# A change to a kernel

A Trainium2 kernel in raw Bass. Each change is traced through the code before it is run; then its result is given, and at the end why.

## The inputs

From the reference program:

~~~python
D_MODEL = 1024
BATCH = 1
SEQ = 512
DEPTH = 2
DEC_BATCH = 8
DEC_SEQ = 1
PAST_LEN = 1024
PAGE_SIZE = 128
DN_HEADS = 4
DN_DK = 128
DN_DV = 128
DN_CONV = 4
DN_CHUNK = 64
DA_HEADS = 4
DA_DH = 64
DA_DV = 2 * DA_DH
FFN_DIM = ((8 * D_MODEL // 3 + 127) // 128) * 128
PLE_DIM = 256
Q_BLOCK = 128
RMS_EPS = 1e-6
DN_QK = DN_HEADS * DN_DK
DN_V = DN_HEADS * DN_DV
DN_CONV_CH = 2 * DN_QK + DN_V
DA_QK = DA_HEADS * 2 * DA_DH
DA_V = DA_HEADS * DA_DV
IN_WIDTHS = (DN_CONV_CH, DN_V, DN_HEADS, DN_HEADS, DA_QK, DA_QK, DA_V, D_MODEL, D_MODEL)
D_IN = DN_CONV_CH + DN_V + 2 * DN_HEADS + 2 * DA_QK + DA_V + 2 * D_MODEL
kernel_name = "hybrid_deltanet_diffattn_macaron_step"
~~~

The reference program's inputs, by name, type and shape:

~~~text
x_prompt: float32 [1, 512, 1024]
x_sample: float32 [8, 1, 1024]
cache_k: float32 [2, 80, 128, 4, 128]
cache_v: float32 [2, 80, 128, 4, 128]
state_delta: float32 [2, 8, 4, 128, 128]
state_conv: float32 [2, 8, 3, 1536]
page_table: int32 [8, 8]
p_prompt: float32 [2, 1, 512, 256]
p_sample: float32 [2, 8, 1, 256]
norm_ffn1: float32 [2, 1024]
ffn1_w1: float32 [2, 1024, 2816]
ffn1_w3: float32 [2, 1024, 2816]
ffn1_w2: float32 [2, 2816, 1024]
norm_mix: float32 [2, 1024]
w_in: float32 [2, 1024, 5640]
dn_conv_w: float32 [2, 4, 1536]
dn_a_log: float32 [2, 4]
dn_dt_bias: float32 [2, 4]
dn_norm: float32 [2, 128]
da_lambda_q1: float32 [2, 64]
da_lambda_k1: float32 [2, 64]
da_lambda_q2: float32 [2, 64]
da_lambda_k2: float32 [2, 64]
da_norm: float32 [2, 128]
w_a: float32 [2, 512, 1024]
w_b: float32 [2, 512, 1024]
w_o: float32 [2, 1024, 1024]
norm_ffn2: float32 [2, 1024]
ffn2_w1: float32 [2, 1024, 2816]
ffn2_w3: float32 [2, 1024, 2816]
ffn2_w2: float32 [2, 2816, 1024]
norm_ple: float32 [2, 1024]
w_ple_gate: float32 [2, 1024, 1024]
w_ple: float32 [2, 256, 1024]
norm_final: float32 [1024]
~~~

## The kernel

This version passes the check below. Parts that the changes do not touch are left out, as marked.

~~~python
import math
from contextlib import ExitStack
import numpy as np
import concourse.bass as bass
from concourse import mybir
ALU = mybir.AluOpType
ACT = mybir.ActivationFunctionType
AXX = mybir.AxisListType.X
F32 = mybir.dt.float32
R32 = mybir.dt.float32r
I32 = mybir.dt.int32
P = 128
# ... lines 13 to 106 left out
        self.sem, self.steps, self.iters, self.bias, self.count = sem, steps, iters, bias, 0
    def at(self, step, layer, i=0):
        n = len(self.steps)
        return layer * (self.iters * n) + i * n + (self.bias + self.steps.index(step) + 1)
# ... lines 111 to 117 left out
def hybrid_trunk(nc, A, O):
    ctx = ExitStack()
    with ctx:
        base = [(nc.sbuf_base + 31) // 32 * 32]
        def at(name, shape, dt, offset):
            return nc.alloc_sbuf_tensor_at(name, shape, dt, offset=offset)
# ... lines 124 to 220 left out
        S, Sd, vn = hr.sb("S", [P, 2, H, P]), hr.sb("Sd", [P, H, P]), hr.sb("vn", [P, 2, 2 * P])
# ... lines 222 to 252 left out
        ps = ctx.enter_context(nc.psum_tensor("ps", [P, 8, 512], F32))
# ... lines 254 to 257 left out
            return ctx.enter_context(nc.semaphore(name))
        NE = 102
        NH = 32
        FREE = 2
        raw_ready = [sem("raw_ready0"), sem("raw_ready1")]
        hi_done = sem("hi_done")
        split_done = sem("split_done")
        block_done = sem("block_done")
        half_done = sem("half_done")
        half_evac = sem("half_evac")
        evac = sem("evac")
        hh_ready = sem("hh_ready")
        h_ready = sem("h_ready")
        h_free = sem("h_free")
        ple_half, pg_ready, sg_ready, x_ready6 = (sem(n) for n in ("ple_half", "pg_ready", "sg_ready", "x_ready6"))
        sq_ready = sem("sq_ready")
        acc_ready = sem("acc_ready")
        sum_ready = sem("sum_ready")
        rt_ready = sem("rt_ready")
        a_done = sem("a_done")
        hl_done, hg_done = sem("hl_done"), sem("hg_done")
        ta_ready, silu_done = sem("ta_ready"), sem("silu_done")
        g_ready, gh_done, gl_done = sem("g_ready"), sem("gh_done"), sem("gl_done")
        outs = sem("outs")
        passed = {n: sem(f"passed_{n}") for n in ("sp", "pe", "dve", "act", "pool")}
        NORMS = 4
        def stand(eng, name):
            eng.sem_inc(passed[name], 1)
        def pair(b):
            return ps[:, b:b + 2, 0:HT]
        def halves(t):
            return t.rearrange("p (a c) -> p a c", a=2)
        def track(name, steps, iters=1, bias=0):
            return Track(sem(name), steps.split(), iters, bias)
        levels = range(1, LV)
        PAGES_HELD = [s * NPAGE + h * 4 + g for h in range(2) for s in range(NSEQ) if h or s > 3 for g in range(4)]
        VALUES = (1, 1, 1, 2, 1, 0, 1, 2, 1, 0, 1, 2, 0, 0, 0, 1, 1, 1)
        loads, late_loads, par_load = sem("loads"), sem("late_loads"), sem("par_load")
        first_hi, first_lo = sem("first_hi"), sem("first_lo")
        x_load = [sem(f"x_load{n}") for n in range(4)]
        start_dve, start_act = sem("start_dve"), sem("start_act")
        y_ready = sem("y_ready")
        half_product, half_evac2, half_gate, half_x, half_sq, half_sum, half_root = (
            sem(n) for n in ("half_product", "half_evac2", "half_gate", "half_x", "half_sq", "half_sum", "half_root"))
        cv_ready = sem("cv_ready")
        cv_done = sem("cv_done")
        cm_load, ba_load, sc_load = sem("cm_load"), sem("ba_load"), sem("sc_load")
        tail_out, s_out, kv_out = (sem(n) for n in ("tail_out", "s_out", "kv_out"))
        st_out = [sem("st_out0"), sem("st_out1")]
        st_load, p_load = [sem("st_load0"), sem("st_load1")], sem("p_load")
        k_load = [sem(f"k_load{n}") for n in range(4)]
        t_pe = track("t_pe", "ba tok gcum sab")
        t_dve = track("t_dve", "csam ba bt ax g kdx sexp sab")
        t_act = track("t_act", "csam w beta softplus decays asam")
        l_act = track("l_act", "sq0 sq1 rt0 rt1", 4)
        l_pe = track("l_pe", "sum0 sum1", 4)
        l_dve = track("l_dve", "n0 n1", 4)
        def per(steps, *of):
            return " ".join(f"{n}{g}" for g in of for n in steps.split())
        lv = " ".join(f"w{l}0 w{l}1 t{l}0 u{l}0 t{l}1 u{l}1" for l in levels[:-1])
        d_pe = track("d_pe", "e0 qk0 x00 x01 kt0 vt0 kt1 vt1 e1 qk1 x10 kt2 vt2 x11 kt3 vt3 u00 t00 u01 t01 "
                     + lv + " w50 w51 u50 u51 kc0 kc1 vn0 ds0 " + " ".join(f"vn{n}" + (f" o{n // 2 - 1}" if n % 2 == 0 else "") + f" ds{n}" for n in range(1, 8)) + " o3")
        d_dve = track("d_dve", "z0 lb0 at0 nt0 qd00 z1 qd01 ke0 kd0 ke1 kd1 lb1 at1 nt1 qd10 qd11 ke2 kd2 ke3 kd3 t00 t01 "
                      + " ".join(f"t{l}0 t{l}1" for l in levels[:-1]) + " kc0 kc1 " + " ".join(f"vn{n} s{n} sd{n}" for n in range(7)) + " vn7 s7")
        d_act = track("d_act", "l0 x00 x01 vt0 vt1 l1 x10 x11 vt2 vt3 u00 u01 "
                      + " ".join(f"w{l}0 w{l}1 u{l}0 u{l}1" for l in levels) + " o0 o1 o2 o3")
        d_pool = track("d_pool", " ".join(f"m{l}0 m{l}1" for l in range(LV)))
        s_pe = track("s_pe", " ".join(f"q{b} r{b} t{b} o{b}0 o{b}1 o{b}2 o{b}3" for b in range(2)))
        s_dve = track("s_dve", "cols " + " ".join(f"z{b} q{b} u{b} x{b} m{b} o{b}0 o{b}1 o{b}2 o{b}3" for b in range(2)))
        s_pool = track("s_pool", "a0 a1")
        q_pe = track("q_pe", "k0 k1 own " + " ".join(f"k{j}" for j in range(2, 16)) + " p " + " ".join(f"v{j}" for j in range(16)) + " so")
        q_dve = track("q_dve", "qz own k0 max c pz o")
        q_act = track("q_act", "exp os")
        q_pool = track("q_pool", "qz pz")
        NI = 4 * H
        def item(i):
# ... lines 334 to 342 stand in the diff
        n_pe = track("n_pe", " ".join(f"sum{k}" for k in range(8)))
        n_dve = track("n_dve", " ".join(f"y{k} yl{k}" for k in range(8)))
        g_act = track("g_act", " ".join(f"s{n}" for n in range(8)) + " h0 h1 h2 h3")
        g_dve = track("g_dve", "m0 l0 m1 l1 m2 l2 m3 l3")
        p_act = track("p_act", "hi")
        p_dve = track("p_dve", "lo")
        e_act = track("e_act", "s", 4)
        e_dve = track("e_dve", "x", 4)
        block = ctx.enter_context(nc.Block())
        def page_index(sp_, n):
            return sp_.value_load(pages[0:1, n:n + 1], min_val=0, max_val=A["cache_v"].shape[1] - 1)
        def cache_pages(sp_, cache, L, t, known):
            s, half = (t % NSEQ, t // NSEQ) if t < 16 else ((t - 16) // 2, t % 2)
            for g in range(4):
                n = s * NPAGE + half * 4 + g
                pg = known[n] if n in known else page_index(sp_, n)
                sp_.dma_start(kb[t % 4][:, g, :], cache[L, bass.ds(pg, 1)].rearrange("o p c -> p (o c)")
                              ).then_inc(k_load[t % 4], 16)
        def cache_ready(eng, L, t):
            eng.wait_ge(k_load[t % 4], (L * 8 + t // 4 + 1) * 64)
        @block.sync
        def _(sp_):
            def load(L, n, p, src, cols=2048):
                sp_.wait_ge(split_done, L * NB + (n + 1))
                half = cols // 2
                for a0 in (0, half):
                    sp_.dma_start(raw[:, p, a0:a0 + half], src[:, a0:a0 + half]).then_inc(raw_ready[p], 16)
            def dyn(w, L, i):
                return w[L, bass.ds(i, 1)].rearrange("o p c -> p (o c)")
            def ffn(L, nb, up, down, first=0):
                with sp_.Fori(first, KF // 2) as i:
                    for p in range(2):
                        load(L, nb + 2 * i + p, p, dyn(up, L, 2 * i + p))
                with sp_.Fori(0, KD) as i:
                    for hf in range(2):
                        load(L, nb + KF + 2 * i + hf, hf, dyn(down, L, 2 * i + hf), cols=11 * P)
            def seq(L, n0, n1):
                for n in range(n0, n1):
                    load(L, n, n % 2, A["w_in"][L, n - B_IN])
            def state_load(L, b):
                sp_.dma_start(st[b][:, :, :], A["state_delta"][L, 4 * b:4 * b + 4].rearrange("s h k v -> k s h v")
                              ).then_inc(st_load[b], 16)
            def state_store(L, b):
                sp_.wait_ge(s_dve.sem, s_dve.at(f"o{b}3", L))
                sp_.dma_start(O["delta_sample"][L, 4 * b:4 * b + 4].rearrange("s h k v -> k s h v"), st[b][:, :, :]
                              ).then_inc(st_out[b], 16)
            def x_in(n):
                sp_.dma_start(X[:, 2 * n:2 * n + 2, :], A["x"][:, 2 * n:2 * n + 2, :]).then_inc(x_load[n], 16)
            load(0, 0, 0, A["ffn1_up"][0, 0])
            sp_.dma_start(par[:, :], A["par"][:, 0:G_LAM]).then_inc(par_load, 16)
            x_in(0)
            for n in range(1, 4):
                x_in(n)
            sp_.dma_start(CC[:, :], A["const_core"]).then_inc(loads, 16)
            load(0, 1, 1, A["ffn1_up"][0, 1])
            sp_.dma_start(lrow[:, :], A["par"][:, G_LAM:NG]).then_inc(late_loads, 16)
            sp_.dma_start(pages[:, :], A["page_table"].rearrange("(o s) g -> o (s g)", o=1)).then_inc(late_loads, 16)
            for L in range(DEPTH):
                ffn(L, 0, A["ffn1_up"], A["ffn1_down"], first=1)
                seq(L, B_IN, B_IN + 2)
                sp_.wait_ge(evac, L * NE + (FREE + 30))
                sp_.dma_start(CM[:, :], A["const_mix"]).then_inc(cm_load, 16)
                sp_.dma_start(scin[:, :, :], A["state_conv"][L]).then_inc(sc_load, 16)
                sp_.dma_start(wba[:, :, :], A["w_ba"][L]).then_inc(ba_load, 16)
                seq(L, B_IN + 2, B_IN + 10)
                sp_.wait_ge(t_dve.sem, t_dve.at("csam", L))
                sp_.wait_ge(sc_load, L * 16 + 16)
                sp_.dma_start(O["conv_tail"][L], rawtail[:, :, :]).then_inc(tail_out, 16)
                sp_.dma_start(O["conv_old"][L], scin[:, :, 8:24]).then_inc(tail_out, 16)
                if L == 0:
                    sp_.wait_ge(late_loads, 32)
                known = {}
                for n in range(4):
                    seq(L, B_IN + 10 + n, B_IN + 11 + n)
                    known.update((m, page_index(sp_, m)) for m in PAGES_HELD[n * len(PAGES_HELD) // 4:(n + 1) * len(PAGES_HELD) // 4])
                sp_.wait_ge(evac, L * NE + 42 + FREE)
# ... lines 419 to 442 left out
                sp_.wait_ge(d_dve.sem, d_dve.at("s7", L))
# ... lines 444 to 446 left out
                sp_.wait_ge(a_pe.sem, a_pe.at("at33", L))
                load(L, B_GATE + 1, 1, A["w_gate"][L, 1])
                sp_.wait_ge(a_pe.sem, a_pe.at("out3", L))
# ... lines 450 to 500 left out
        def _(pe):
# ... lines 502 to 593 left out
            for L in range(DEPTH):
# ... lines 595 to 624 left out
                nc.tensor.matmul(ps[0:NSEQ, 6, 64:72], BA[:, SEQ:T], CC[:, C_FOLD:C_FOLD + 2 * H], start=True, stop=True
                                 ).then_inc(t_pe.on("tok", L), 1)
# ... lines 627 to 647 left out
                def decay(G):
                    pe.wait_ge(d_dve.sem, d_dve.at(f"z{G}", L))
# ... lines 650 to 654 left out
                def grams(G):
                    if G:
                        pe.wait_ge(d_dve.sem, d_dve.at("nt0", L))
# ... lines 658 to 674 left out
                def tokens(p):
# ... lines 676 to 678 left out
                    else:
                        pe.wait_ge(d_dve.sem, d_dve.at(f"kd{p - 2}", L))
                        pe.wait_ge(d_act.sem, d_act.at(f"vt{p - 2}", L))
                    for v in range(2):
# ... lines 683 to 686 left out
                        last.then_inc(d_pe.on(f"vt{p}" if v else f"kt{p}", L), 1)
# ... lines 688 to 694 left out
                def invert_first(G):
                    pe.wait_ge(d_pool.sem, d_pool.at(f"m0{G}", L))
                    if G:
                        pe.wait_ge(d_dve.sem, d_dve.at("kd3", L))
                        pe.wait_ge(d_act.sem, d_act.at("vt2", L))
                    else:
                        pe.wait_ge(d_act.sem, d_act.at("x11", L))
                        pe.wait_ge(d_dve.sem, d_dve.at("nt1", L))
# ... lines 703 to 706 left out
                def invert_low(l, G):
                    pe.wait_ge(d_pool.sem, d_pool.at(f"m{l}{G}", L))
                    pe.wait_ge(d_dve.sem, d_dve.at(f"t{l - 1}{G}", L))
# ... lines 710 to 759 left out
                def key(t):
# ... lines 761 to 764 left out
                    elif s == 0:
                        pe.wait_ge(q_dve.sem, q_dve.at("qz", L))
                        pe.wait_ge(d_dve.sem, d_dve.at("nt1", L))
# ... lines 768 to 772 left out
                def probs():
                    pe.wait_ge(q_dve.sem, q_dve.at("c", L))
                    pe.wait_ge(d_dve.sem, d_dve.at("kc0", L))
# ... lines 776 to 778 left out
                def value(j):
                    s, half = j // 2, j % 2
                    cache_ready(pe, L, 16 + j)
                    if j == 0:
                        pe.wait_ge(q_dve.sem, q_dve.at("pz", L))
                        pe.wait_ge(s_dve.sem, s_dve.at("o13", L))
                    for g in range(4):
                        last = nc.tensor.matmul(ps[32 * g:32 * g + 32, 3, :], Pz[:, 4 * half + g, 32 * s:32 * s + 32], kb[j % 4][:, g, :],
                                                start=j == 0, stop=j == 15)
                    last.then_inc(q_pe.on(f"v{j}", L), 1)
                def sample_out():
                    pe.wait_ge(q_act.sem, q_act.at("os", L))
                    for h in range(H):
                        last = nc.tensor.matmul(ps[:, 3, h * NSEQ:(h + 1) * NSEQ], Osb[:, h * P:(h + 1) * P],
                                                CM[:, M_SEL + h * NSEQ:M_SEL + (h + 1) * NSEQ], start=True, stop=True)
                    last.then_inc(q_pe.on("so", L), 1)
                def att_tok(h):
                    if h:
                        pe.wait_ge(a_act.sem, a_act.at(f"at{h - 1}3", L))
                    else:
                        pe.wait_ge(q_dve.sem, q_dve.at("max", L))
                    for t in range(4):
                        last = tr(ps[:, 6, t * P:(t + 1) * P], U[:, U_V + h, t * P:(t + 1) * P])
                    last.then_inc(a_pe.on(f"vt{h}", L), 1)
                def att_scores(h, q):
                    n = (q + 1) * P
                    if h or q:
                        pe.wait_ge(a_dve.sem, a_dve.at(f"max{h}{q - 1}" if q else f"max{h - 1}3", L))
                    else:
                        pe.wait_ge(d_dve.sem, d_dve.at("kc0", L))
                    for m in range(2):
                        r = slice(HD * m, HD * (m + 1))
                        last = nc.tensor.matmul(ps[:, 4 + m, 0:n], U[r, U_Q + h, q * P:(q + 1) * P], U[r, U_K + h, 0:n],
                                                start=True, stop=True)
                    last.then_inc(a_pe.on(f"score{h}{q}", L), 1)
                def att_tr(h, q):
                    pe.wait_ge(a_dve.sem, a_dve.at(f"attn{h}{q}", L))
                    pe.wait_ge(a_act.sem, a_act.at(f"at{h}{q - 1}" if q else f"vt{h}", L))
                    for t in range(q + 1):
                        last = tr(ps[:, 6, t * P:(t + 1) * P], sc[:, q % 2, 0, t * P:(t + 1) * P])
                    last.then_inc(a_pe.on(f"at{h}{q}", L), 1)
                def att_out(h):
                    pe.wait_ge(a_act.sem, a_act.at(f"at{h}3", L))
                    if h:
                        pe.wait_ge(a_act.sem, a_act.at(f"out{h - 1}", L))
                    else:
                        pe.wait_ge(q_dve.sem, q_dve.at("pz", L))
                    for t in range(4):
                        last = nc.tensor.matmul(ps[:, 7, t * P:SEQ], vtok[:, h % 2, t * P:(t + 1) * P], aT[:, t, t * P:SEQ],
                                                start=t == 0, stop=t == 3)
                    last.then_inc(a_pe.on(f"out{h}", L), 1)
                def scan_new(n):
                    G, x = n // 4, n % 4
                    if n:
                        pe.wait_ge(d_dve.sem, d_dve.at(f"s{n - 1}", L))
                    else:
                        pe.wait_ge(d_dve.sem, d_dve.at("kc1", L))
                        pe.wait_ge(d_act.sem, d_act.at("u51", L))
                    for a in range(2):
                        for h in (2 * a, 2 * a + 1):
                            b = part(h % 2)
                            last = nc.tensor.matmul(ps[b, 0, wide(0, h)], Ui[b, G, cell(x, h)], Vt[b, n // 2, wide(n % 2, h)],
                                                    start=True, stop=n == 0)
                        if n:
                            for h in (2 * a, 2 * a + 1):
                                last = nc.tensor.matmul(ps[part(h % 2), 0, wide(0, h)], U[:, 4 + h, CH * n:CH * (n + 1)],
                                                        S[:, n % 2, turn(h), :], start=False, stop=True)
                    last.then_inc(d_pe.on(f"vn{n}", L), 1)
                def scan_state(n):
                    pe.wait_ge(d_dve.sem, d_dve.at(f"vn{n}", L))
                    if n % 2 == 0 and n:
                        pe.wait_ge(d_act.sem, d_act.at(f"o{n // 2 - 1}", L))
                    for h in range(H):
                        b = part(h % 2)
                        last = nc.tensor.matmul(ps[:, 1 + h % 2, wide(0, h)], Kd[b, n // 2, wide(n % 2, h)], vn[b, n % 2, wide(0, h)],
                                                start=True, stop=True)
# ... lines 855 to 860 stand in the diff
                        if n:
                            for h in (2 * a, 2 * a + 1):
                                nc.tensor.matmul(out(h), S[:, n % 2, turn(h), :], U[:, h, CH * n:CH * (n + 1)], start=True, stop=False)
                        for h in (2 * a, 2 * a + 1):
                            b = part(h % 2)
                            last = nc.tensor.matmul(out(h), vn[b, n % 2, wide(0, h)], attnT[b, G, cell(x, h)], start=n == 0, stop=True)
                    if y:
                        last.then_inc(d_pe.on(f"o{n // 2}", L), 1)
                decay(0)
                grams(0)
                expand(0, 0)
                block_low(L, 51, 43, 7)
                expand(0, 1)
                tokens(0)
                tokens(1)
                decay(1)
                grams(1)
                expand(1, 0)
                tokens(2)
                expand(1, 1)
                tokens(3)
                key(0)
                invert_first(0)
                key(1)
                own_score()
                state_read(0)
                key(2)
                invert_first(1)
                state_back(0)
                key(3)
                for l in levels:
                    invert_low(l, 0)
                    if l < LV - 1:
                        key(3 * l + 1)
                    else:
                        state_outer(1, 1)
                    if l == 2:
                        state_outer(0, 2)
                    elif l == 3:
                        state_read(1)
                    invert_low(l, 1)
                    if l == 1:
                        state_turn(0)
                    elif l == 4:
                        state_turn(1)
                    if l < LV - 1:
                        key(3 * l + 2)
                    if l == 1:
                        state_outer(0, 0)
                    invert(l, 0)
                    if l == 1:
                        state_outer(0, 1)
                    elif l == 2:
                        state_outer(0, 3)
                    elif l == 3:
                        state_back(1)
                    elif l == 4:
                        state_outer(1, 0)
                    else:
                        state_outer(1, 2)
                    if l < LV - 1:
                        key(3 * l + 3)
                    invert(l, 1)
                kcd(0)
                kcd(1)
                att_tok(0)
# ... lines 927 to 932 stand in the diff
                        att_tr(*divmod(i - 2, 4))
                    if i < NI:
                        if i % 2:
                            scan_state(i // 2)
                        else:
                            scan_new(i // 2)
                    if i > 1 and i % 2 == 0 and i <= NI:
                        scan_out(i // 2 - 1)
# ... lines 941 to 947 stand in the diff
                sample_out()
                pe.wait_ge(d_dve.sem, d_dve.at("s7", L))
                pe.wait_ge(d_act.sem, d_act.at("o3", L))
                def head_sum(k):
                    pe.wait_ge(n_act.sem, n_act.at(f"sq{k}", L))
                    if k > 1:
                        pe.wait_ge(n_act.sem, n_act.at(f"rt{k - 2}", L))
                    else:
                        pe.wait_ge(a_act.sem, a_act.at("out3", L))
                    for c in range(2):
                        last = nc.tensor.matmul(ps[:, 4 + 2 * (k % 2) + c, 0:HT], ones, tb[:, k % 2, c * HT:(c + 1) * HT],
                                                start=True, stop=True)
                    last.then_inc(n_pe.on(f"sum{k}", L), 1)
                def gate_mid(j):
                    head_sum(j)
                    if j == 0:
                        pe.wait_ge(q_dve.sem, q_dve.at("o", L))
                for j in range(8):
                    block_low(L, B_GATE + j, 44 + j, 8 + j, mid=lambda: gate_mid(j))
                pe.wait_ge(n_dve.sem, n_dve.at("yl3", L))
                pe.wait_ge(evac, L * NE + (52 + FREE))
                for t, (i, j) in enumerate(AB):
                    n = B_GATE + 8 + i
                    if j == 0:
                        split_ready(L, n)
                    elif i == 0:
                        pe.wait_ge(n_dve.sem, n_dve.at("yl7", L))
                    banks_ready(L, 52 + t)
                    product(n % 2, 256, 4, 2, Yh, Yl, 4 * (t % 2), k0=4 * j, at=1024 * j, done=block_done if j else a_done)
                for i in range(4):
                    block8(L, B_O + i, 60 + i, i % 2, None, rh=Mh, rl=Ml,
                           before=(lambda k: pe.wait_ge(g_dve.sem, g_dve.at(f"l{k // 2}", L))) if i == 0 else None)
                ffn(L, B_UP2, 64, 2, 1)
                pe.wait_ge(p_dve.sem, p_dve.at("lo", L))
                stand(pe, "pe")
                for i in range(4):
                    if i % 2 == 0:
                        split_ready(L, B_PLE + i // 2)
                    banks_ready(L, 94 + i)
                    product(i // 2, 512, 2, 2, PTh, PTl, 4 * (i % 2), at=256 * (i % 2), done=block_done if i % 2 else a_done)
                def ple_sum(k):
                    if k == 5:
                        banks_ready(L, 99)
                        norm_sum(L, 3)
                for i in range(4):
                    split_ready(L, B_PLE + 2 + i)
                    banks_ready(L, 98 + i)
                    if i == 1:
                        pe.wait_ge(rt_ready, L * NORMS + 4)
                    if i < 3:
                        product(i % 2, 256, KD, 2, Hh, Hl, 4 * (i % 2), before=None if i else ple_sum)
                    else:
                        product(1, 256, KD, 1, Hh, Hl, 4, done=ple_half)
                        if L + 1 < DEPTH:
                            product(1, 256, KD, 1, Hh, Hl, 6, at=P, each=h_free)
            for c in range(2):
                for k in range(KD):
                    o = k * 256 + P
                    h, l = whi[:, 1, o:o + P], wlo[:, 1, o:o + P]
                    for n, (w, x) in enumerate(((h, Hh), (h, Hl), (l, Hh))):
                        last = nc.tensor.matmul(ps[:, 6 + c, 0:HT], w, x[:, k, c * HT:(c + 1) * HT],
                                                start=k == 0 and n == 0, stop=k == KD - 1 and n == 2)
                last.then_inc(half_product, 1)
            for c in range(2):
                pe.wait_ge(half_evac2, c + 1)
                pe.wait_ge(acc_ready, DEPTH * NH - 1)
                nc.tensor.matmul(ps[:, 6 + c, 0:HT], ones, acc[:, c * HT:(c + 1) * HT], start=True, stop=False)
                pe.wait_ge(half_sq, c + 1)
                nc.tensor.matmul(ps[:, 6 + c, 0:HT], ones, ta[:, 1, c * HT:(c + 1) * HT], start=False, stop=True
                                 ).then_inc(half_sum, 1)
        def split_chunk_act(act, L, nj, m, par, ready):
            ready()
            act.wait_ge(h_ready, L * NH + KD * nj + m + 1)
            nc.scalar.activation(ta[:, par, :], Xc(m), ACT.Square).then_inc(sq_ready, 1)
            nc.scalar.activation(col(Hh, m), Xc(m), ACT.Copy, scale=gain(L, nj, m)).then_inc(hh_ready, 1)
        def split_chunk_dve(dve, L, nj, m, par):
# ... lines 1024 to 1038 left out
        def _(act):
# ... lines 1040 to 1095 left out
            for L in range(DEPTH):
# ... lines 1097 to 1152 left out
                def decay(G):
                    act.wait_ge(d_pe.sem, d_pe.at(f"e{G}", L))
                    if G:
                        act.wait_ge(d_dve.sem, d_dve.at("nt0", L))
# ... lines 1157 to 1159 left out
                def expand(G, b):
                    act.wait_ge(d_pe.sem, d_pe.at(f"x{G}{b}", L))
                    if G or b:
                        act.wait_ge(d_dve.sem, d_dve.at("qd00" if b and not G else f"qd{G}0" if b else "qd01", L))
                    A_(Eb[:, :], ps[:, 7, :], ACT.Exp).then_inc(d_act.on(f"x{G}{b}", L), 1)
                def values(p):
                    act.wait_ge(d_pe.sem, d_pe.at(f"vt{p}", L))
                    A_(Vt[:, p, :], ps[:, 1 + 2 * (p % 2), :], ACT.Copy).then_inc(d_act.on(f"vt{p}", L), 1)
# ... lines 1168 to 1176 left out
                def att_tok(h):
                    act.wait_ge(a_pe.sem, a_pe.at(f"vt{h}", L))
                    if h > 1:
                        act.wait_ge(a_pe.sem, a_pe.at(f"out{h - 2}", L))
                    A_(vtok[:, h % 2, :], ps[:, 6, :], ACT.Copy).then_inc(a_act.on(f"vt{h}", L), 1)
                def att_exp(h, q):
                    n = (q + 1) * P
                    act.wait_ge(a_dve.sem, a_dve.at(f"max{h}{q}", L))
# ... lines 1185 to 1188 left out
                def att_tr(h, q):
                    act.wait_ge(a_pe.sem, a_pe.at(f"at{h}{q}", L))
                    A_(aT[:, 0:q + 1, q * P:(q + 1) * P], ps[:, 6, 0:(q + 1) * P].rearrange("p (t c) -> p t c", c=P), ACT.Copy
                       ).then_inc(a_act.on(f"at{h}{q}", L), 1)
                def att_out(h):
                    act.wait_ge(a_pe.sem, a_pe.at(f"out{h}", L))
# ... lines 1195 to 1225 left out
                for i in range(NI + 2):
                    if i >= 6 and i % 4 == 2:
                        att_out((i - 6) // 4)
                    if i > 1:
                        att_tr(*divmod(i - 2, 4))
                    if i > 1 and i % 4 == 0:
                        scan_out(i // 4 - 1)
                    if i < NI:
                        if i > 1 and i % 4 == 1:
                            att_tok(i // 4)
                        att_exp(*divmod(i, 4))
                        if i in (9, 11, 13):
                            normal((i - 9) // 2)
                    elif i == NI:
# ... lines 1240 to 1338 left out
        def _(pool):
# ... lines 1340 to 1355 left out
            for L in range(DEPTH):
# ... lines 1357 to 1361 left out
                def mask(l, G):
# ... lines 1363 to 1365 left out
                    else:
                        pool.wait_ge(d_dve.sem, d_dve.at(f"nt{G}", L))
# ... lines 1368 to 1389 left out
                for h in range(H):
                    if h > 1:
                        pool.wait_ge(a_dve.sem, a_dve.at(f"max{h - 2}3", L))
                    elif h == 0:
                        pool.wait_ge(d_dve.sem, d_dve.at("kc1", L))
# ... lines 1395 to 1398 left out
        def _(dve):
# ... lines 1400 to 1476 left out
            for L in range(DEPTH):
# ... lines 1478 to 1539 left out
                dve.wait_ge(t_pe.sem, t_pe.at("tok", L))
# ... lines 1541 to 1578 left out
                def spread(G):
# ... lines 1580 to 1582 left out
                    TT(z, inner(g), rows(M_UPC), ALU.mult).then_inc(d_dve.on(f"z{G}", L), 1)
                def decays(G):
# ... lines 1585 to 1587 left out
                    TT(flat(Lb[:, :]), flat(Lx[:, :]), inner(negb[:, 2 * G:2 * G + 2, :]), ALU.mult).then_inc(d_dve.on(f"lb{G}", L), 1)
                    dve.wait_ge(d_pe.sem, d_pe.at(f"qk{G}", L))
                    gram = ps[:, 5:7, :].rearrange("p y (z a c) -> p (y z) a c", a=2, c=CH)
                    TT(flat(attnT[:, G, :]), flat(Lx[:, :]), gram[:, :, 0], ALU.mult).then_inc(d_dve.on(f"at{G}", L), 1)
                    dve.drain()
                    TT(flat(NT[:, G, :]), flat(Lb[:, :]), gram[:, :, 1], ALU.mult).then_inc(d_dve.on(f"nt{G}", L), 1)
                def queries(G, b):
                    dve.wait_ge(d_act.sem, d_act.at(f"x{G}{b}", L))
                    q = U[:, b:4:2, 256 * G:256 * (G + 1)].rearrange("p a (x c) -> p a x c", x=4)
                    TT(q, q, grid(Eb[:, :]), ALU.mult).then_inc(d_dve.on(f"qd{G}{b}", L), 1)
                def keys(p):
                    dve.wait_ge(d_pe.sem, d_pe.at(f"kt{p}", L))
                    k = bank4(2 * (p % 2))
                    TT(Ke[:, p, :].rearrange("p (h c) -> p h c", h=H), k, col4(egn[:, p, :]), ALU.mult).then_inc(d_dve.on(f"ke{p}", L), 1)
                    TT(Kd[:, p, :].rearrange("p (h c) -> p h c", h=H), k, col4(ekd[:, p, :]), ALU.mult).then_inc(d_dve.on(f"kd{p}", L), 1)
                def level(l, G):
                    dve.wait_ge(d_pe.sem, d_pe.at(f"t{l}{G}", L))
                    V.tensor_copy(Tm[:, G, :], ps[:, TB[G], :]).then_inc(d_dve.on(f"t{l}{G}", L), 1)
                def kcd(G):
# ... lines 1607 to 1610 left out
                    last.then_inc(d_dve.on(f"kc{G}", L), 1)
# ... lines 1612 to 1700 left out
                def att_max(h, q):
                    n = (q + 1) * P
                    dve.wait_ge(a_pe.sem, a_pe.at(f"score{h}{q}", L))
                    if q > 1:
                        dve.wait_ge(a_pe.sem, a_pe.at(f"at{h}{q - 2}", L))
                    elif h:
                        dve.wait_ge(a_pe.sem, a_pe.at(f"at{h - 1}{q + 2}", L))
                    if q == 0:
                        dve.wait_ge(a_pool.sem, a_pool.at(f"b{h}", L))
                    for m in range(2):
                        V.tensor_tensor_reduce(out=sc[:, q % 2, m, 0:n], in0=bias[h % 2][:, SEQ - n:SEQ], in1=ps[:, 4 + m, 0:n],
                                               scale=1.0, scalar=NEG, op0=ALU.add, op1=ALU.max, accum_out=mx[:, q % 2, m:m + 1])
                    dve.drain()
                    V.tensor_scalar(nm[:, q % 2, :], mx[:, q % 2, :], -SCALE, None, ALU.mult).then_inc(a_dve.on(f"max{h}{q}", L), 1)
                def att_probs(h, q):
                    n, j = (q + 1) * P, q % 2
                    dve.wait_ge(a_act.sem, a_act.at(f"exp{h}{q}", L))
                    V.reciprocal(rc[:, j, :], sm[:, j, :])
                    dve.drain()
                    TT(rc[:, j, 1:2], rc[:, j, 1:2], nlam[:, :], ALU.mult)
                    V.tensor_scalar(sc[:, j, 0, 0:n], sc[:, j, 0, 0:n], rc[:, j, 0:1], None, ALU.mult)
                    dve.drain()
                    V.scalar_tensor_tensor(out=sc[:, j, 0, 0:n], in0=sc[:, j, 1, 0:n], scalar=rc[:, j, 1:2], in1=sc[:, j, 0, 0:n],
                                           op0=ALU.mult, op1=ALU.add).then_inc(a_dve.on(f"attn{h}{q}", L), 1)
                def scan_new(n):
                    dve.wait_ge(d_pe.sem, d_pe.at(f"vn{n}", L))
                    b = beta[:, n // 2, 2 * (n % 2):2 * (n % 2) + 2]
                    TT(vn[:, n % 2, :].rearrange("p (a c) -> p a c", a=2), ps[:, 0, 0:256].rearrange("p (a c) -> p a c", a=2), col4(b), ALU.mult
                       ).then_inc(d_dve.on(f"vn{n}", L), 1)
                def scan_state(n):
                    dve.wait_ge(d_pe.sem, d_pe.at(f"ds{n}", L))
                    ds = ps[:, 1:3, 0:256].rearrange("p r (a c) -> p r a c", a=2)
                    new = (Sfin[:, :, :] if n == 7 else S[:, (n + 1) % 2, :, :]).rearrange("p (r a) c -> p r a c", r=2)
                    sd = Sd[:, :, :].rearrange("p (r a) c -> p r a c", r=2)
                    if n:
                        last = TT(new, sd, ds, ALU.add)
                    else:
                        last = V.tensor_copy(new, ds)
                    last.then_inc(d_dve.on(f"s{n}", L), 1)
                    if n < 7:
                        dve.drain()
                        TT(sd, new, dl[:, :, n + 1, :].unsqueeze(3).broadcast_to([P, 2, 2, P]), ALU.mult).then_inc(d_dve.on(f"sd{n}", L), 1)
                dve.drain()
                spread(0)
                dve.drain()
                V.tensor_copy(dq[:, :, :, 1], U[:, 0:4, SEQ:T].rearrange("p h s -> p s h"))
                V.tensor_copy(dq[:, :, :, 0], U[:, 4:8, SEQ:T].rearrange("p h s -> p s h"))
                V.tensor_copy(dv[:, :, :], U[:, 8:12, SEQ:T].rearrange("p h s -> p s h"))
                dve.drain()
                TT(bk[:, :, :], dq[:, :, :, 0], sab[:, 1, :, :], ALU.mult)
                TT(qk[:, :, :], dq[:, :, :, 0], dq[:, :, :, 1], ALU.mult).then_inc(s_dve.on("cols", L), 1)
                query_mask()
                low_u(6)
                decays(0)
                queries(0, 0)
                low_u(7)
                spread(1)
                queries(0, 1)
                for p in range(2):
                    keys(p)
                decays(1)
                queries(1, 0)
                queries(1, 1)
                for p in range(2, 4):
                    keys(p)
                state_spread(0)
                level(0, 0)
                state_copy(0)
                level(0, 1)
                own_sum()
                state_new(0)
                for l in levels:
                    if l == 1:
                        state_rows(0)
                        state_add(0, 0)
                    elif l == 2:
                        scores(0)
                        state_add(0, 2)
                    if l == 3:
                        state_copy(1)
                    if l < LV - 1:
                        level(l, 0)
                    if l == 1:
                        state_add(0, 1)
                    elif l == 2:
                        state_add(0, 3)
                        state_spread(1)
                    elif l == 3:
                        state_new(1)
                    elif l == 4:
                        state_add(1, 0)
                    if l < LV - 1:
                        level(l, 1)
                    if l == 3:
                        state_rows(1)
                scores(1)
                state_add(1, 1)
                state_add(1, 2)
                coefs()
                kcd(0)
                kcd(1)
                state_add(1, 3)
                prob_mask()
                dve.wait_ge(st_out[0], L * 16 + 16)
# ... lines 1805 to 1818 stand in the diff
                for m in range(KD):
                    dve.wait_ge(hg_done, L * KD + m + 1)
                    if m == 3:
                        dve.wait_ge(d_pe.sem, d_pe.at("o3", L))
                    V.scalar_tensor_tensor(out=Hl[:, m, :], in0=X[:, m, :], scalar=gain(L, 1, m), in1=Hh[:, m, :].bitcast(F32),
                                           op0=ALU.mult, op1=ALU.subtract).then_inc(hl_done, 1)
                dve.wait_ge(q_pe.sem, q_pe.at("v15", L))
                lo(L, B_GATE + 1, 1)
                dve.wait_ge(q_pe.sem, q_pe.at("so", L))
                TT(aq[:, :, :], U[:, U_V:U_V + 4, SEQ:T], po[:, :, :].rearrange("p s h -> p h s"), ALU.mult)
                dve.drain()
                TT(U[:, U_Q:U_Q + 4, SEQ:T], aq[:, :, :], ps[:, 3, 0:32].rearrange("p (h s) -> p h s", h=H), ALU.add
                   ).then_inc(q_dve.on("o", L), 1)
                dve.wait_ge(kv_out, L * 16 + 16)
                dve.wait_ge(tail_out, L * 32 + 32)
                dve.wait_ge(s_out, L * 32 + 32)
                dve.wait_ge(st_out[1], L * 16 + 16)
                def gate_half(j, m):
                    if m:
                        done(L, B_GATE + j)
                    else:
                        dve.wait_ge(half_done, L * 16 + (9 + j))
                    TT(halves(sg[:, j % 2, 2 * (j // 2) + m, :]), pair(2 * m), halves(R[:, :]), ALU.mult
                       ).then_inc(evac if m else half_evac, 1)
                def head_norm(k):
                    y = U[:, 8 + k if k < 4 else U_Q + k - 4, :]
                    dve.wait_ge(n_act.sem, n_act.at(f"rt{k}", L))
                    V.reciprocal(ta[:, k % 2, :], ta[:, k % 2, :])
                    dve.drain()
                    last = V.scalar_tensor_tensor(out=y, in0=y, scalar=gains[:, 72 + L:73 + L] if k < 4 else gda[:, 0:1],
                                                  in1=ta[:, k % 2, :], op0=ALU.mult, op1=ALU.mult)
                    if k < 4:
                        dve.drain()
                        last = TT(y, y, U[:, U_Z + k, :], ALU.mult)
                    last.then_inc(n_dve.on(f"y{k}", L), 1)
                def head_low(k):
                    y = U[:, 8 + k if k < 4 else U_Q + k - 4, :]
                    dve.wait_ge(n_act.sem, n_act.at(f"yh{k}", L))
                    TT(Yl[:, k, :], y, Yh[:, k, :].bitcast(F32), ALU.subtract).then_inc(n_dve.on(f"yl{k}", L), 1)
                for j in range(8):
                    gate_half(j, 0)
                    if j:
                        head_low(j - 1)
                    gate_half(j, 1)
                    head_norm(j)
                    lo(L, B_GATE + 2 + j, j % 2)
                head_low(7)
                for t, (i, j) in enumerate(AB):
                    if j:
                        done(L, B_GATE + 8 + i)
                    else:
                        dve.wait_ge(a_done, L * 6 + (i + 1))
                    dve.wait_ge(g_act.sem, g_act.at(f"s{2 * i + j}", L))
                    for q in range(2):
                        x = sg[:, j, 2 * i + q, :]
                        last = TT(halves(x), pair(4 * (t % 2) + 2 * q), halves(x), ALU.mult)
                    last.then_inc(evac, 1)
                    if j:
                        dve.drain()
                        x = sg[:, 0, 2 * i:2 * i + 2, :]
                        TT(x, x, sg[:, 1, 2 * i:2 * i + 2, :], ALU.add).then_inc(g_dve.on(f"m{i}", L), 1)
                        lo(L, B_GATE + 10 + i, i % 2)
                        dve.wait_ge(g_act.sem, g_act.at(f"h{i}", L))
                        TT(Ml[:, 2 * i:2 * i + 2, :], x, Mh[:, 2 * i:2 * i + 2, :].bitcast(F32), ALU.subtract
                           ).then_inc(g_dve.on(f"l{i}", L), 1)
                for i in range(4):
                    done(L, B_O + i)
                    for q in range(2):
                        m = 2 * i + q
                        last = TT(halves(Xc(m)), pair(4 * (i % 2) + 2 * q), halves(Xc(m)), ALU.add)
                    last.then_inc(evac, 1)
                    lo(L, B_O + 2 + i, i % 2)
                    for q in range(2):
                        split_chunk_dve(dve, L, 2, 2 * i + q, q)
                norm_rec(L, 2)
                ffn(L, B_UP2, 64, 2, 1)
# ... lines 1895 to 1993 left out
    both = np.stack([a["dn_a_log"], a["dn_dt_bias"]])
# ... lines 1995 to 2043 left out
~~~

## The check

Each version is built for the chip and then run in the instruction-level simulator with its race detector on. The run must end, and the outputs must be finite and agree with the reference within bounds. A version can fail by a data race, a semaphore race, a deadlock, NaN or inf, wrong values, a read of memory that it has not written, or a refusal by the build. The simulator fills memory that was never written with NaN and refuses most reads of bytes that still belong to an earlier tile.

## Change 1, to the kernel above

~~~diff
--- before.py
+++ after.py
@@ -334,9 +334,9 @@
             return f"{i // 4}{i % 4}"
         def stage(i, turned, tok, now, out):
             return ((f" {out}{(i - 6) // 4}" if i >= 6 and i % 4 == 2 else "") + (f" {turned}{item(i - 2)}" if i > 1 else "")
-                    + (f" {tok}{i // 4}" if i < NI and i % 4 == 1 and i > 1 else "") + (f" {now}{item(i)}" if i < NI else ""))
-        a_pe = track("a_pe", "vt0" + "".join(stage(i, "at", "vt", "score", "out") for i in range(NI + 2)) + " out3")
-        a_dve = track("a_dve", " ".join((f"attn{item(i - 1)} " if i else "") + (f"max{item(i)}" if i < NI else "") for i in range(NI + 1)))
+                    + (f" {tok}{i // 4}" if i < NI and i % 4 == 1 and i > 1 else "") + (f" {now}{item(i)}" if now and i < NI else ""))
+        a_pe = track("a_pe", "vt0" + "".join((f" score{item(i)}" if i < NI else "") + stage(i, "at", "vt", "", "out") for i in range(NI + 2)) + " out3")
+        a_dve = track("a_dve", " ".join((f"max{item(i)}" if i < NI else "") + (f" attn{item(i - 1)}" if i else "") for i in range(NI + 1)))
         a_act = track("a_act", "vt0" + "".join(stage(i, "at", "vt", "exp", "out") for i in range(NI + 2)) + " out3")
         a_pool = track("a_pool", " ".join(f"b{h}" for h in range(H)))
         n_act = track("n_act", " ".join(f"rt{k - 1} sq{k} yh{k - 1}" if k else "sq0" for k in range(8)) + " rt7 yh7")
@@ -855,6 +855,8 @@
                     last.then_inc(d_pe.on(f"ds{n}", L), 1)
                 def scan_out(n):
                     G, x, y = n // 4, n % 4, n % 2
+                    if n == 7:
+                        pe.wait_ge(d_dve.sem, d_dve.at("s7", L))
                     def out(h):
                         return ps[:, 1 + h % 2, 256 + h // 2 * P + CH * y:256 + h // 2 * P + CH * (y + 1)]
                     for a in range(2):
@@ -927,6 +929,8 @@
                 state_outer(1, 3)
                 probs()
                 for i in range(NI + 2):
+                    if i < NI:
+                        att_scores(*divmod(i, 4))
                     if i >= 6 and i % 4 == 2:
                         att_out((i - 6) // 4)
                     if i > 1:
@@ -941,7 +945,6 @@
                     if i < NI:
                         if i > 1 and i % 4 == 1:
                             att_tok(i // 4)
-                        att_scores(*divmod(i, 4))
                     for j in range(sum(VALUES[0:i]), sum(VALUES[0:i + 1])):
                         value(j)
                 att_out(H - 1)
@@ -1805,14 +1808,14 @@
                 dve.wait_ge(d_pe.sem, d_pe.at("u51", L))
                 for i in range(NI + 1):
                     if i < NI:
+                        att_max(*divmod(i, 4))
+                    if i:
+                        att_probs(*divmod(i - 1, 4))
+                    if i < NI:
                         if i % 2:
                             scan_state(i // 2)
                         else:
                             scan_new(i // 2)
-                    if i:
-                        att_probs(*divmod(i - 1, 4))
-                    if i < NI:
-                        att_max(*divmod(i, 4))
                 dve.wait_ge(q_pe.sem, q_pe.at("v13", L))
                 dve.wait_ge(split_done, L * NB + (B_GATE + FREE))
                 lo(L, B_GATE, 0)
~~~

### Trace

1. Hunks in order.
- Track strings: `a_pe` puts `score{i}` first in each trip; `a_dve` becomes max(i), attn(i-1). `stage` accepts an empty `now`; `a_act` is unchanged.
- PE `scan_out`: a wait for `s7` when n == 7 (banks 1, 2).
- PE loop: `att_scores(i)` moves to the head of the trip (banks 4, 5).
- The old `att_scores` call after `att_tok` is removed.
- DVE loop: was scan(i), probs(i-1), max(i); is now max(i), probs(i-1), scan(i). It touches `sc`, `mx`, `nm`, `rc`, `sm`, `vn`, `S`, `Sd`.

2. Do the increments match the tracks? PE trip 0 issues score00 after vt0; trip 5 issues score11, at03, vt1; trip 6 issues score12, out0, at10; trip 17 issues at33, then out3. The string gives the same order. DVE: max00; max01 attn00; and so on to max33 attn32; attn33. With `now=""` the guard drops empty `now` names. The ACT loop still runs out, at, vt, exp. Counts agree.

3. Is there a cycle? In trip i, PE score(i) needs max(i-1). PE at(i-2) needs attn(i-2), from DVE trip i-1, and ACT at(i-3). DVE max(i) needs score(i) and at(i-2), both issued by PE before its scan of trip i. DVE attn(i-1) needs exp(i-1), from ACT trip i-1. DVE scan(i) needs PE scan(i), which needs DVE scan(i-1). ACT trip 4k takes o{k-1} before exp(4k); PE issues it in trip 4k after `scan_new(2k)`, which needs only s{2k-1} from DVE trip 4k-1. Trip 16: attn33 needs exp33, already allowed by max33. No cycle closes among these waits.

4. Can max(i) overwrite `sc[:, q % 2]` early? Item i-2 used that slot. For q > 1 the wait is `at{h}{q-2}`, for q < 2 with h > 0 it is `at{h-1}{q+2}`: item i-2 both ways. `nm` of that parity was read by exp(i-2), which attn(i-2) waited for in DVE trip i-1. `sm` is rewritten by exp(i) after max(i), itself after attn(i-2). `rc` of the other parity is separate. With item i-1 alive while max(i) runs, two slots suffice.

5. Same-engine hazards on DVE: the Trainium skill says (VectorE page) that a read after write needs more than queue order. `mx` to `nm` keeps its drain; `rc` and `sc` inside `att_probs` keep theirs. `Sd` written in trip 2n-1 is read in trip 2n+1, with drains from max and probs between. max(i+1) follows scan(i), which writes only `vn`, `S`, `Sd`. Closed.

6. Banks 4, 5: score(i) overwrites what max(i-1) read; `att_scores` waits `max{h}{q-1}` or `max{h-1}3`. `att_exp` depends on max, not on a named score bank; its body is partly left out. The first score waits only `d_dve.at("kc0")`, while formerly `scan_new(0)` stood in front with `kc1` and ACT `u51`. Does banks 4/5 traffic of `kcd(1)` or u51 remain? Their bodies are left out, so this cannot be settled in print. The wait on `kc0` was redundant behind `kc1`, and it now serves as the actual guard.

7. Banks 1, 2: `scan_out` writes the banks from which DVE reads `ds`. The PSUM page makes even disjoint columns of one bank a collision. For n < 7, `scan_new(n+1)` in the same trip, i = 2n+2, waited for `s{n}`. For n = 7 at i = 16 there is no `scan_new`; the old cover was attn(14) after DVE scan(15). In the new order attn32 precedes s7, so that cover is lost. `pe.wait_ge(d_dve.sem, d_dve.at("s7", L))` restores it exactly; s7 comes from DVE trip 15 and needs ds7 from PE trip 15, so no deadlock.

8. Scan buffers: `S[(n+1) % 2]` is overwritten after ds{n}, PE trip 2n+1; `scan_out(n-1)` read it in PE trip 2n. `vn[n % 2]` is overwritten after vn{n}, PE trip 2n; `scan_out(n-2)` ran in trip 2n-2. `scan_state(n)` waits vn{n} and, for even n, o{n/2-1}. Unaffected.

9. DVE trip 0: max00 writes `sc` without vn0 first. The printed `d_pe` u51 wait before the loop, DVE's own kc1 and `b0` stand in front. Pool's b0 waits kc1, already issued. Later, bias reuse is held by `max{h-2}3`.

10. ACT `normal` at i = 9, 11, 13 follows max(i), which no longer implies scan(i). Which bytes it writes and waits for is left out. max(9) still implies PE trip 8, including `scan_out(3)`. After the loop PE waits s7 and o3, and SP waits at33, out3.

11. Weighing: no printed fault is found. The riskiest access is `scan_out(7)` into banks 1 and 2, closed by the new s7 wait. Residual doubt lies in hidden bank use before score00 and in aliases of `normal`. The forecast is a pass.

Verdict before the run: it passes the check (chance of passing: 82 in 100).

### Result

The version passed the check. It also gave the right result on a Trainium2 chip.

## Why change 1 passed

A near version failed with a data race:

~~~text
PsumBankConflict: PSUM bank conflict (core 0): PE WRITE(ps) and the earlier DVE READ(ps) both use PSUM bank 1, partitions 0-31, and nothing orders them: the earlier instruction is DVE instruction #560 and engine PE is only synchronized with DVE instructions through #559.
Prior Instruction I-18672 : DVE TensorTensor wait:S[d_pe]>=69 out=[dt.float32@Sfin_119_set:[[512, 128], [1, 512]]] in=[dt.float32@Sd_130_set:[[512, 128], [1, 512]], dt.float32@ps_set+512:[[4096, 128], [512, 2], [1, 256]]] op=AluOpType.add  update:S[d_dve]++1
[cut]
~~~

From that version to this one:

~~~diff
--- before.py
+++ after.py
@@ -856,4 +856,6 @@
                 def scan_out(n):
                     G, x, y = n // 4, n % 4, n % 2
+                    if n == 7:
+                        pe.wait_ge(d_dve.sem, d_dve.at("s7", L))
                     def out(h):
                         return ps[:, 1 + h % 2, 256 + h // 2 * P + CH * y:256 + h // 2 * P + CH * (y + 1)]
~~~

The weak place is `scan_out(7)`. It writes `ps[:, 1 + h % 2, 256 + ...]`, banks 1 and 2, while DVE's `scan_state(7)` reads `ps[:, 1:3, 0:256]`. The columns are disjoint, but the skill's PSUM page makes two engines in the same bank and quadrant a collision.

For n below 7, `scan_new(n + 1)` in the same PE trip waits for `s{n}`. Trip 16 has no `scan_new`. The earlier code was covered by `att_tr` of item 14, which waits for `attn32`; DVE issued that after `scan_state(7)`. The new DVE order puts `att_probs` first, so `attn32` precedes `s7` and proves nothing about it.

The message fits: DVE #560 writes `Sfin`, which `scan_state` does only at n == 7, and waits `S[d_pe]>=69`. Counting the track gives `ds7` as step 69 (48 steps through u51, 52 through ds0, 69 at ds7). PE is synchronized through #559, likely the last instruction of `attn32`. The only differing lines are `if n == 7:` and `pe.wait_ge(d_dve.sem, d_dve.at("s7", L))`, which close it. No cycle arises: DVE's s7 needs ds7, issued by PE in trip 15. The printed result reports this version right on the chip; no chip run of the near version is shown.

The trace in hindsight. The forecast was right. Step 7 decided it: it found the lost `attn32` cover and the wait that replaces it, which is the near version's fault.

Step 6 is false in "it now serves as the actual guard": `probs()`, called just before the loop, already waits for `kc0`, so the wait in `att_scores` is still redundant. Step 8 says "for even n"; the code has `if n % 2 == 0 and n`, so n = 0 has no such wait.

Steps 6 and 10 rested on left-out lines (`kcd`, the u51 evacuation, `normal`). The result settles both doubts for this version: the checker found no race there. It does not show which waits protect them.

To carry over. When work on one engine is reordered so that a signal is raised earlier, list what each waiter got for free from instructions formerly ahead of it, and check the last trip separately, where the usual next-iteration wait is absent; for PSUM compare banks and quadrants, not columns.
